# A change to a kernel

A Trainium2 kernel in Tile. Each change is traced through the code before it is run; then its result is given, and at the end why.

## The inputs

From the reference program:

~~~python
D_MODEL = 2048
BATCH = 1
SEQ = 128
DEPTH = 1
DEC_BATCH = 1
DEC_SEQ = 512
PAST_LEN = 256
GRID_W = 64
HEAD_DIM = 128
ATTN_WIDTH = D_MODEL // 2
NA_HEADS = ATTN_WIDTH // HEAD_DIM
POOL_WIDTH = D_MODEL - ATTN_WIDTH
POOL_GROUPS = 4
POOL_GROUP_WIDTH = POOL_WIDTH // POOL_GROUPS
POOL_WINDOWS = (2, 4, 8, 16)
MIX_WIDTH = ATTN_WIDTH + POOL_WIDTH
IN_WIDTH = 3 * ATTN_WIDTH + POOL_WIDTH
WIN_R_MAX = 8
WIN_C = 16
STRIP_C = 2 * WIN_C
Q_BLOCK = 128
D_FF = ((8 * D_MODEL + 3 * 256 - 1) // (3 * 256)) * 256
EPS = 1e-6
NEG = -1e30
kernel_name = "hybrid_natten_poolmix_flow_step"
_drawn_inputs = setup_inputs
def setup_inputs(seed: int = 0) -> dict:
    key = jax.random.key(seed)
    ks = jax.random.split(key, 24)
    f32 = jnp.float32
    def nrm(k, shape, scale):
        return jax.random.normal(k, shape, f32) * scale
    def gain(k, shape):
        return 1.0 + 0.05 * jax.random.normal(k, shape, f32)
    return {
        "x_prompt": nrm(ks[0], (BATCH, SEQ, D_MODEL), 1.0),
        "x_sample": nrm(ks[1], (DEC_BATCH, DEC_SEQ, D_MODEL), 1.0),
        "cache_k": nrm(ks[2], (DEC_BATCH, DEPTH, PAST_LEN, NA_HEADS, HEAD_DIM), 1.0),
        "cache_v": nrm(ks[3], (DEC_BATCH, DEPTH, PAST_LEN, NA_HEADS, HEAD_DIM), 1.0),
        "c": nrm(ks[4], (DEC_BATCH, D_MODEL), 1.0),
        "c_ctx": nrm(ks[5], (D_MODEL,), 1.0),
        "w_ada": nrm(ks[6], (DEPTH, D_MODEL, 6 * D_MODEL), 0.5 * D_MODEL ** -0.5),
        "b_ada": nrm(ks[7], (DEPTH, 6 * D_MODEL), 0.02),
        "norm1_g": gain(ks[8], (DEPTH, D_MODEL)),
        "w_in": nrm(ks[9], (DEPTH, D_MODEL, IN_WIDTH), D_MODEL ** -0.5),
        "q_norm_g": gain(ks[10], (DEPTH, HEAD_DIM)),
        "k_norm_g": gain(ks[11], (DEPTH, HEAD_DIM)),
        "rpb": nrm(ks[12], (DEPTH, NA_HEADS, 2 * WIN_R_MAX - 1, 2 * WIN_C - 1), 0.1),
        "w_pool": nrm(ks[13], (DEPTH, POOL_GROUPS, POOL_GROUP_WIDTH, POOL_GROUP_WIDTH), POOL_GROUP_WIDTH ** -0.5),
        "pool_scale": gain(ks[14], (DEPTH, POOL_WIDTH)),
        "out_norm_attn_g": gain(ks[15], (DEPTH, ATTN_WIDTH)),
        "out_norm_pool_g": gain(ks[16], (DEPTH, POOL_WIDTH)),
        "w_out": nrm(ks[17], (DEPTH, MIX_WIDTH, D_MODEL), MIX_WIDTH ** -0.5),
        "norm2_g": gain(ks[18], (DEPTH, D_MODEL)),
        "w_gate": nrm(ks[19], (DEPTH, D_MODEL, D_FF), D_MODEL ** -0.5),
        "w_up": nrm(ks[20], (DEPTH, D_MODEL, D_FF), D_MODEL ** -0.5),
        "w_down": nrm(ks[21], (DEPTH, D_FF, D_MODEL), D_FF ** -0.5),
    }
def setup_inputs(seed=0):
    import zlib
    import numpy as np
    out = dict(_drawn_inputs(seed))
    spreads = {}
    factors = {'q_norm_g': 7.568,
     'rpb': 7.637,
     'pool_scale': 5.6,
     'out_norm_attn_g': 5.533,
     'out_norm_pool_g': 5.673,
     'norm2_g': 4.224}
    for name, (base, spread) in spreads.items():
        noise = np.random.default_rng([zlib.crc32(name.encode()), seed]).standard_normal(out[name].shape)
        drawn = base * np.exp(spread * noise) if base else spread * noise
        out[name] = __import__('jax').numpy.asarray(drawn.astype(out[name].dtype))
    for name, factor in factors.items():
        out[name] = (out[name] * factor).astype(out[name].dtype)
    return out
~~~

## The kernel

This version passes the check below. Parts that the changes do not touch are left out, as marked.

~~~python
from contextlib import ExitStack
from types import SimpleNamespace
import concourse.bass as bass
import concourse.tile as tile
from concourse import mybir
from concourse.masks import make_identity
from concourse._compat import with_exitstack
F32 = mybir.dt.float32
F32R = mybir.dt.float32r
BF16 = mybir.dt.bfloat16
AF = mybir.ActivationFunctionType
ALU = mybir.AluOpType
AX = mybir.AxisListType
ENG = mybir.EngineType
PSUM = bass.MemoryType.PSUM
P = 128
D = 2048
NKT = D // P
NKP = NKT // 2
NT = 5
TOK = NT * P
HB = TOK // 2
HX = HB + 2
SMP = 512
HEADS = 8
DH = 128
AW = 1024
FF = 5632
NPAIR = FF // 256
# ... lines 30 to 35 left out
RPB_H = 15 * 31
RPB_PAD = 16
RW = 265
# ... lines 39 to 42 left out
def tile_hybrid_step(
# ... lines 44 to 52 left out
    w_ada: bass.AP,
# ... lines 54 to 61 left out
    y_prompt: bass.AP,
    y_sample: bass.AP,
    new_k: bass.AP,
    new_v: bass.AP,
):
# ... lines 67 to 71 left out
    def token_ap(sample, prompt, t, c0, cn):
        if t == NT - 1:
            return dram_ap(prompt, c0, [[D, P], [1, cn]])
        return dram_ap(sample, t * 16 * D + c0, [[D, 16], [GRID_W * D, ROWS], [1, cn]])
# ... lines 76 to 80 left out
    const = ctx.enter_context(tc.tile_pool(name="const", bufs=1))
    dram = ctx.enter_context(tc.tile_pool(name="dram", bufs=1, space=bass.MemoryType.DRAM))
    cp = ctx.enter_context(tc.tile_pool(name="cp", bufs=1, side="right", reuse_waits="tile"))
# ... lines 84 to 86 left out
    def c_tile(i):
        return cp.tile([P, 2 * HX], F32, tag=f"c{i}", name=f"c{i}", bufs=1)
    def quarters(tiles, w):
        return [t[:, h * w : h * w + w] for t in tiles for h in range(2)]
# ... lines 91 to 93 left out
    x2_s = dram.tile([NKT, P, TOK], F32, name="x2_s")
    c_s = dram.tile([P, NKT, 32], F32, name="c_s")
    x_s = dram.tile([NKT, P, TOK], F32, name="x_s")
    h2_s = dram.tile([NKT, P, TOK], F32, name="h2_s")
    yh_s = dram.tile([NPAIR, P, 7, HB], F32, name="yh_s")
    yl_s = dram.tile([NPAIR, P, 7, HB], F32, name="yl_s")
# ... lines 100 to 107 left out
    c4 = wp.tile([P, NKT, 32], F32, name="c4")
    nc.vector.memset(c4, 0.0)
    for s, v in ((0, V_C), (1, V_CC)):
        nc.scalar.activation(c4[:, :, s], vec[:, v : v + NKT], AF.Silu)
    nc.sync.dma_start(c_s, c4)
    gs = {1: const.tile([P, NKT, 2], F32, name="gs1"), 2: const.tile([P, NKT, 2], F32, name="gs2")}
    sh = {1: const.tile([P, NKT, 2], F32, name="sh1"), 2: const.tile([P, NKT, 2], F32, name="sh2")}
    gate_c = {2: const.tile([P, NKT, 2], F32, name="g1c"), 5: const.tile([P, NKT, 2], F32, name="g2c")}
    gk = const.tile([P, 2], F32, name="gk")
    nc.vector.tensor_scalar(gk[:, 0:1], vec[:, V_QG : V_QG + 1], DH**-0.5, None, op0=ALU.mult)
    nc.vector.tensor_tensor(gk[:, 1:2], gk[:, 0:1], vec[:, V_KG : V_KG + 1], op=ALU.mult)
    def rstd(out, ss, n, width):
        nc.vector.tensor_scalar(out, ss, 1.0 / width, EPS, op0=ALU.mult, op1=ALU.add)
        nc.gpsimd.tensor_tensor(out, out, nhalf[:, :n], op=ALU.pow)
    def load_k(w, k0, nk, c0, cn, raw):
        nc.sync.dma_start(
            raw.rearrange("p (k n) -> p k n", k=nk),
            w[k0 * P : (k0 + nk) * P, c0 : c0 + cn].rearrange("(k p) n -> p k n", p=P),
        )
        return raw
    def split(raw):
        hi = wp.tile([P, 512], F32R, tag="whi", name="whi", bufs=4)
        lo = wp.tile([P, 512], F32R, tag="wlo", name="wlo", bufs=4)
        nc.scalar.copy(hi, raw)
        nc.gpsimd.tensor_tensor(lo, raw, hi.bitcast(F32), op=ALU.subtract)
        return hi, lo
    def mm3(out, xhi, xlo, whi, wlo, first, last):
        mm(out, lhsT=xhi, rhs=whi, start=first, stop=False)
        mm(out, lhsT=xhi, rhs=wlo, start=False, stop=False)
        mm(out, lhsT=xlo, rhs=whi, start=False, stop=last)
    def finish_mod(which, k0, n, scale, shift, sh_vec, sc_vec):
        v_n = V_N1 if which == 1 else V_N2
        if scale is not None:
            bsc = vec[:, V_BADA + sc_vec * NKT + k0 :][:, :n].unsqueeze(2).broadcast_to([P, n, 2])
            gain = vec[:, v_n + k0 :][:, :n].unsqueeze(2).broadcast_to([P, n, 2])
            dst = gs[which][:, k0 : k0 + n, :]
            nc.vector.tensor_tensor(dst, scale, bsc, op=ALU.add)
            nc.vector.scalar_tensor_tensor(dst, dst, 1.0, gain, op0=ALU.add, op1=ALU.mult)
        if shift is not None:
            bsh = vec[:, V_BADA + sh_vec * NKT + k0 :][:, :n].unsqueeze(2).broadcast_to([P, n, 2])
            nc.vector.tensor_tensor(sh[which][:, k0 : k0 + n, :], shift, bsh, op=ALU.add)
    h_hi = [hp.tile([P, TOK], F32R, name=f"hhi{k}") for k in range(NKT)]
    h_lo = [hp.tile([P, TOK], F32R, name=f"hlo{k}") for k in range(NKT)]
    sp_cm, sp = pool("start")
    pp_cm, pp = pool("start_ps", space=PSUM)
    vacc = [[vc.tile([P, 512], F32, name=f"v{t}{vb}") for vb in range(2)] for t in range(NT)]
# ... lines 154 to 162 stand in the diff
                    w_ada[k * P : (k + nk) * P, c0 : c0 + m].rearrange("(k p) n -> p k n", p=P),
                )
            for kt in range(k, k + nk):
                j = kt % 4
                mm(
                    acc[32 * j : 32 * j + 32, 0 : 2 * m],
                    lhsT=c4[:, kt, :],
                    rhs=raw[:, kt - k, :],
                    start=kt < 4,
                    stop=kt >= NKT - 4,
                    tile_position=(0, 32 * j),
                )
            yield
        au = c_tile(2 + flip)
        nc.scalar.copy(au[:, 0 : 2 * m], acc[:, 0 : 2 * m])
        yield
        tr = pp.tile([P, 512], F32, tag="ada", name="tr", bufs=2)
        for q in range(2 * n):
            nc.tensor.transpose(tr[:, q * P : (q + 1) * P], au[:, q * P : (q + 1) * P], ident)
        red = sp.tile([P, 4, 2], F32, tag="red", name="red", bufs=2)
        nc.vector.tensor_reduce(
            red[:, 0 : 2 * n, :],
            tr[:, 0 : 2 * m].rearrange("p (c j s) -> p c s j", c=2 * n, j=4)[:, :, 0:2, :],
            axis=AX.X,
            op=ALU.add,
        )
        finish_mod(1, k0, n, red[:, 0:n, :], red[:, n : 2 * n, :], 0, 1)
    def turn(kt):
        ps_s = pp.tile([P, 512], F32, tag="tp", name="ps_s")
        ps_p = pp.tile([P, P], F32, tag="tq", name="ps_p")
        for t in range(4):
            nc.tensor.transpose(ps_s[:, t * P : (t + 1) * P], xn[t][:, kt * P : (kt + 1) * P], ident)
        nc.tensor.transpose(ps_p, xn[4][:, kt * P : (kt + 1) * P], ident)
        h = c_tile(kt % 2)[:, 0:TOK]
        hi, lo = h_hi[kt], h_lo[kt]
        for src, s, sl in ((ps_s, 0, slice(0, SMP)), (ps_p, 1, slice(SMP, TOK))):
            g, b = gs[1][:, kt, s : s + 1], sh[1][:, kt, s : s + 1]
            nc.scalar.activation(hi[:, sl], src, AF.Identity, bias=b, scale=g)
            nc.vector.tensor_scalar(h[:, sl], src, g, b, op0=ALU.mult, op1=ALU.add)
        nc.gpsimd.tensor_tensor(lo, h, hi.bitcast(F32), op=ALU.subtract)
    starts = [(0, 1), (1, 1)] + [(k, 2) for k in range(2, NKT, 2)]
    done = [0]
    def ada_stream():
        for b, block in enumerate(starts):
            yield from ada_start(*block, b % 2)
            done[0] = b + 1
    stream = ada_stream()
    def ada_until(b):
        while done[0] < b:
            next(stream, None)
    xn = []
    for t in range(NT):
        xn.append(sp.tile([P, D], F32, name=f"x{t}"))
        nc.sync.dma_start(xn[t], token_ap(x_sample, x_prompt, t, 0, D))
    ada_until(1)
    ss1 = sp.tile([P, NT], F32, name="ss1")
    rs1 = sp.tile([P, NT], F32, name="rs1")
    for t, xt in enumerate(xn):
        junk = wp.tile([P, 1024], F32, tag="raw", name="junk", bufs=3).bitcast(BF16)
        nc.scalar.activation(junk, xt, AF.Square, accum_out=ss1[:, t : t + 1])
        rstd(rs1[:, t : t + 1], ss1[:, t : t + 1], 1, D)
        nc.vector.tensor_scalar(xt, xt, rs1[:, t : t + 1], None, op0=ALU.mult)
    def store_v(vb):
        col = slice(vb * 512, vb * 512 + 512)
        for t in range(NT):
            nc.sync.dma_start(v_s[t * P : (t + 1) * P, col], vacc[t][vb])
# ... lines 229 to 235 stand in the diff
    IN_BLOCKS = [(3 * AW + 256 * i, 2 * HEADS + 2 * i) for i in range(4)]
    for i in range(4):
        IN_BLOCKS += [(256 * i, 2 * i), (AW + 256 * i, HEADS + 2 * i)]
    OUT_K = (4, 5, 6, 7, 0, 1, 2, 3)
    steps = [pair_of(w_in, i, c0) for c0, _ in IN_BLOCKS for i in range(NKP)]
    steps += [pair_of(w_out, i, j * 256) for j in range(8) for i in OUT_K]
    steps += [pair_of(w, i, q * 256) for q in range(NPAIR) for w in (w_gate, w_up) for i in range(NKP)]
    steps += [pair_of(w_down, p, j * 256) for p0, p1 in GROUPS for j in range(8) for p in range(p0, p1)]
    raws, xs = {}, {}
    fetched, summed = set(), set()
    def places(f, a, b):
        v = f[:, a, :]
        part, inner = list(v.ap)
        stride = f[:, 1, :].offset - f[:, 0, :].offset
        return bass.AP(tensor=v.tensor, offset=v.offset, ap=[part, [(b - a) * stride, 2], inner])
    def fetch(s):
        if s < len(steps) and s not in fetched:
            fetched.add(s)
            raws[s] = f = gu.tile([P, 8, P], F32, tag="wf", name="wf", bufs=3)
            nc.sync.dma_start(f[:, 4:8, :].rearrange("p s n -> p (s n)").rearrange("p (k n) -> p k n", k=2), steps[s])
    def sums(s, eng=nc.gpsimd):
        if s < len(steps) and s not in summed:
            summed.add(s)
            f = raws[s]
            tt = lambda o, a, b, op: eng.tensor_tensor(o, a, b, op=op)
            tt(f[:, 0, :], f[:, 7, :], f[:, 5, :], ALU.add)
            tt(f[:, 1, :], f[:, 0, :], f[:, 6, :], ALU.subtract)
            tt(f[:, 2:4, :], places(f, 6, 4), places(f, 7, 1), ALU.subtract)
    def x_hi(s):
        if s in raws and s not in xs:
            hi = gu.tile([P, 7, P], F32R, tag="xhi", name="xhi", bufs=3)
            lo = gu.tile([P, 7, P], F32R, tag="xlo", name="xlo", bufs=3)
            nc.scalar.copy(hi, raws[s][:, 0:7, :])
            xs[s] = hi, lo
    def x_lo(s, eng=nc.vector):
        if s in raws:
            f, (hi, lo) = raws.pop(s), xs[s]
            eng.tensor_tensor(lo, f[:, 0:7, :], hi.bitcast(F32), op=ALU.subtract)
# ... lines 274 to 279 left out
    def y_sum(y, i, eng):
        if y[0] is None:
            s_next[0] += 1
            y[0] = sum_pools[s_next[0] % len(sum_pools)].tile(list(y[1].shape), F32, tag="S", name="S", bufs=1)
        s, g = y
        tt = lambda o, a, b: eng.tensor_tensor(o, a, b, op=ALU.subtract)
# ... lines 286 to 291 left out
    def split_given(y, op, hi=True, lo=True, eng=nc.vector):
        _, g = y
        if hi:
            nc.scalar.copy(op[0][:, 4:7, :], g[:, 0:3, :])
        if lo:
            eng.tensor_tensor(op[1][:, 4:7, :], g[:, 0:3, :], op[0][:, 4:7, :].bitcast(F32), op=ALU.subtract)
    def split_sums(y, op, hi=True, lo=True, eng=nc.vector, part=slice(0, 4)):
        s, _ = y
        if hi:
            nc.scalar.copy(op[0][:, 0:4, :], s)
        if lo:
            eng.tensor_tensor(op[1][:, part, :], s[:, part, :], op[0][:, part, :].bitcast(F32), op=ALU.subtract)
# ... lines 304 to 306 left out
    def at(s, fn, *args):
        jobs.setdefault(s, []).append((fn, args))
    now = [0]
    def banks(w, n=7):
        return [psum.tile([P, HX], F32, tag="p", name="pp", bufs=7)[:, 0:w] for _ in range(n)]
    def products(ps, x, y, first, last, order):
        for n in order:
            b, (i, j) = ps[n], PRODUCTS[n]
            mm(b, lhsT=x[0][:, i, :], rhs=y[j][0], start=first, stop=False)
            mm(b, lhsT=x[0][:, i, :], rhs=y[j][1], start=False, stop=False)
            mm(b, lhsT=x[1][:, i, :], rhs=y[j][0], start=False, stop=last)
    def combine(ps, c):
        p1, p6, p5, p7, p3, p4, p2 = ps
        add = lambda o, a, b: nc.vector.tensor_tensor(o, a, b, op=ALU.add)
        nc.scalar.copy(c[0], p1)
        add(c[3], c[0], p6)
        add(c[1], c[3], p5)
        add(c[2], c[3], p7)
        add(c[3], c[2], p5)
        add(c[1], c[1], p3)
        add(c[2], c[2], p4)
        add(c[0], c[0], p2)
    def step(ps, y, first, out, order=range(7)):
        s = now[0]
        now[0] = s + 1
# ... lines 332 to 335 left out
        for fn, args in jobs.pop((s, 0), ()):
            fn(*args)
        products(ps, xs.pop(s), y, first, out is not None, order)
# ... lines 339 to 341 left out
        for fn, args in jobs.pop((s, 1), ()):
# ... lines 343 to 346 left out
    plan, makers, held = [], {}, {}
    E = {"DVE": nc.vector, "Pool": nc.gpsimd}
# ... lines 349 to 352 left out
    def op(eng, dur, key, fn, after=(), uses=(), lat=0.0):
# ... lines 354 to 362 left out
    def issue(begin=None, window=0.25):
# ... lines 364 to 366 left out
        while plan:
            ready = []
            for o in plan:
# ... lines 370 to 381 left out
                _, t, eng = min(
# ... lines 383 to 386 left out
            first = min(r[0] for r in ready)
            t, o, wanted, eng, dur = min((r for r in ready if r[0] <= first + window), key=lambda r: r[1].key)
# ... lines 389 to 400 left out
    def dma(key, kb, pairs, after=(), uses=()):
# ... lines 402 to 406 left out
    def on(names, key, n, fn, after=(), uses=(), copy=False):
# ... lines 408 to 412 left out
    def copy_to(e, out, src, scale=None):
# ... lines 414 to 457 left out
    def take(key, g, s, after=()):
        got = op("none", 0.0, key, lambda: None, (*taken, *after), (g,))
        taken[:] = [op("none", 0.0, key, lambda: None, (got,), (s,))]
        return got
# ... lines 462 to 468 left out
    def plan_split(key, y, g, s, w, get, given, summed):
        hi_g = on("ACT", key, 3 * w, lambda e: split_given(y(), get(), lo=False), given, (g,))
        lo_g = on("DVE Pool", key, 3 * w, lambda e: split_given(y(), get(), hi=False, eng=E[e]), (hi_g,), (g,))
        hi_s = on("ACT", key, 4 * w, lambda e: split_sums(y(), get(), lo=False), summed, (s, g))
        out = [lo_g]
        for part in (slice(0, 2), slice(2, 4)):
            out.append(
                on(
# ... lines 477 to 479 left out
                    lambda e, part=part: split_sums(y(), get(), hi=False, eng=E[e], part=part),
# ... lines 481 to 486 left out
    def plan_h(i, key):
        g, s = place("f"), place("f")
        y = lambda: (four(s, HB), four(g, HB))
        def join(e, j):
            d = g.tile[:, 2 * j * HB : 2 * j * HB + TOK]
            kt = 2 * i + j
            E[e].tensor_tensor(d, h_hi[kt].bitcast(F32), h_lo[kt].bitcast(F32), op=ALU.add)
        got = take(key, g, s)
        joined = [on("DVE Pool", key, TOK, lambda e, j=j: join(e, j), (got,), (g,)) for j in range(2)]
        summed = plan_y_sums(key, y, g, s, HB, joined)
        def hi(e):
            t_tiles[i] = [tl.tile([P, 3, HB], F32R, name=f"t{n}{i}") for n in ("hi", "lo")]
            nc.scalar.copy(h_hi[2 * i + 1][:, HB:TOK], four(s, HB)[:, 0, :])
            nc.scalar.copy(t_tiles[i][0], four(s, HB)[:, 1:4, :])
        def lo(e, part):
            if part == 0:
# ... lines 503 to 506 left out
        his = on("ACT", key, 4 * HB, hi, summed, (s,))
        return [
            on("DVE Pool", key, n, lambda e, part=part: lo(e, part), (his,), (s,)) for part, n in ((0, HB), (1, 3 * HB))
        ]
    def h_operand(i):
        out = []
        for h, t in zip((h_hi, h_lo), t_tiles[i]):
            even, odd = h[2 * i], h[2 * i + 1]
            out.append([odd[:, HB:TOK], t[:, 0, :], t[:, 1, :], t[:, 2, :], even[:, 0:HB], even[:, HB:TOK], odd[:, 0:HB]])
        return list(zip(*out))
    turn(0)
    for b, (k0, n) in enumerate(starts):
        more = b + 1 < len(starts)
        if not more:
            close(sp_cm)
            gu = ctx.enter_context(tc.tile_pool(name="gu", bufs=1, side="right", reuse_waits="tile"))
# ... lines 523 to 526 left out
        for vb in range(2):
            raw = load_k(w_in, k0, n, 2 * AW + vb * 512, 512, wp.tile([P, 1024], F32, tag="raw", name="raw", bufs=3)[:, 0 : n * 512])
            ws = [split(raw[:, i * 512 : i * 512 + 512]) for i in range(n)]
            for t in range(NT):
# ... lines 531 to 537 left out
                else:
                    nc.vector.tensor_tensor(dst, ps, dst, op=ALU.add)
                if b:
                    next(stream, None)
# ... lines 542 to 553 left out
    ps_cm, psum = pool("in_ps", space=PSUM)
    def ada_end(v, n, tr, red):
        nc.vector.tensor_reduce(
            red, tr.rearrange("p (c j s) -> p c s j", c=4, j=4)[:, :, 0:2, :], axis=AX.X, op=ALU.add
        )
        if v == 4:
            finish_mod(2, 4 * n, 4, red, None, 3, 4)
        elif v == 3:
            finish_mod(2, 4 * n, 4, None, red, 3, 4)
# ... lines 563 to 609 stand in the diff
    def drain(gen):
        for _ in gen:
            pass
    ADA = [(2, n) for n in range(4)] + [(4, n) for n in range(4)] + [(3, n) for n in range(4)]
    ADA_IN = 8
    def store_in(c, tile0):
        for i in range(2):
            nc.sync.dma_start(p_s[tile0 + i], c[i][:, 0:TOK])
    kind("f", 4, lambda i: fp.tile([P, 4 * HB], F32, tag=f"f{i}", name=f"f{i}", bufs=1))
    ready = [plan_h(i, 2.83 * i - 8) for i in range(NKP)]
    fetch(3)
    plan_first()
    group = plan_steps(NKP, 0.0, HB, h_operand, lambda i: ready[i], EARLY_FIRST)
    issue(window=0.1)
    for b, (_, tile0) in enumerate(IN_BLOCKS):
        c = [c_tile(2 * (b % 2) + n) for n in range(2)]
        if b == 0:
# ... lines 627 to 639 stand in the diff
            drain(ada)
            close(ad_cm)
            f_cm, fpl = pool("fa", side="right")
            early_cm, early = pool("early", side="right")
    close(tl_cm)
    close(hp_cm)
    close(ps_cm)
    hopA = ctx.enter_context(tc.tile_pool(name="hopA", bufs=1, reuse_waits="tile"))
    ssa = hopA.tile([P, NT, HEADS], F32, name="ssa")
    small = hopA.tile([P, 64], F32, name="small")
    def slot_tile(i, part, dtype):
        hop = hopA if i < 4 else hopB
        return hop.tile([P, 7 * HX], dtype, tag=f"{part}{i}", name=f"y{part}{i}", bufs=1)
    def slot(i, w):
        return [slot_tile(i, n, F32R)[:, 0 : 7 * w].rearrange("p (s n) -> p s n", s=7) for n in ("hi", "lo")]
    att_cm, att = pool("att")
    ps_cm, psum = pool("att_ps", space=PSUM)
    LEAD = 10.0
    att_kinds = set()
    def sb_kind(name, shape, n):
        att_kinds.add(name)
        kind(name, n, lambda i: att.tile(shape, F32, tag=f"{name}{i}", name=f"{name}{i}", bufs=1), LEAD)
    for name, shape, n in (
# ... lines 663 to 675 left out
        ("at", [P, NT, DH], 2),
# ... lines 677 to 679 left out
        ("red", [P, 4, 2], 2),
    ):
        sb_kind(name, shape, n)
    kind("f", 3, lambda i: fpl.tile([P, 4 * HX], F32, tag=f"f{i}", name=f"f{i}", bufs=1))
    for name in ("q", "k"):
        held[name][0] = 0.0
        makers[name] = lambda i, name=name: (att if i else early).tile(
            [P, TOK], F32, tag=f"{name}{i}", name=f"{name}{i}", bufs=1
        )
    for name, n in (("s", 2), ("tp", 2), ("o", 1), ("x", 3), ("y", 0)):
        att_kinds.add(name)
        kind(name, n, lambda i, name=name: psum.tile([P, 512], F32, tag=f"{name}{i}", name=name, bufs=1), LEAD)
    cmask = att.tile([P, 4, 256], F32, name="cmask")
    kgb = att.tile([P, DH], F32, name="kgb")
    def act(key, n, fn, after=(), uses=()):
        return on("ACT", key, n, lambda e: fn(), after, uses)
    def dve(key, n, fn, after=(), uses=()):
        return on("DVE", key, n, lambda e: fn(), after, uses)
    def affine(out, ss, width):
        nc.vector.tensor_scalar(out, ss, 1.0 / width, EPS, op0=ALU.mult, op1=ALU.add)
    def power(out, n):
        nc.gpsimd.tensor_tensor(out, out, nhalf[:, :n], op=ALU.pow)
    def rows_of(cols, diag, eng=nc.vector):
        eng.tensor_tensor(
# ... lines 704 to 706 left out
            op=ALU.mult,
# ... lines 708 to 712 left out
    UNIT = 3.4
# ... lines 714 to 719 left out
    def plan_head(h):
        hc = slice(h * DH, (h + 1) * DH)
        key = UNIT * (NT * h - 4)
        b = SimpleNamespace(**{n: place(n) for n in ("q", "k", "ck", "rt", "v", "ckT", "diag", "kn", "kp", "at", "aT", "r")})
        early = key - UNIT * 6
        k_in = dma(early, 330, lambda: [(b.k.tile, p_s[HEADS + h])], (), (b.k,))
        q_in = dma(early, 330, lambda: [(b.q.tile, p_s[h])], (), (b.q,))
        first = RPB_PAD + h * RPB_H + 7 * 31 + 15 - 16 + RW - 1
        rt_in = dma(
            early, 136, lambda: [(b.rt.tile, dram_ap(rpb, rpb.shape[0] - 1 - first, [[1, 16], [31, 8], [1, RW]]))], (), (b.rt,)
        )
        ck_in = dma(early, 131, lambda: [(b.ck.tile, cache_k[:, hc].rearrange("(c p) d -> p c d", p=P))], (), (b.ck,))
# ... lines 732 to 744 left out
        for n, (src, src_in) in enumerate(((b.k, k_in), (b.q, q_in))):
# ... lines 746 to 768 left out
        for c0, c1 in CUTS:
# ... lines 770 to 816 left out
        for t in range(NT):
# ... lines 818 to 823 left out
            if t < 4:
                def bias(e, t=t, bm=bm):
# ... lines 826 to 863 left out
            ex = act(
                key,
                n + 180,
                lambda s=s, pr=pr, st=st, n=n, rq=rq: nc.scalar.activation(
# ... lines 868 to 870 left out
                    bias=st.tile[:, 0:1],
                    scale=rq(),
# ... lines 873 to 920 left out
        for c0, c1 in CUTS:
# ... lines 922 to 939 left out
    zt = [slot_tile(3, "hi", F32), slot_tile(3, "lo", F32), slot_tile(2, "hi", F32)]
    z = [zt[e // 3][:, e % 3 * TOK : (e % 3 + 1) * TOK] for e in range(8)]
    sqs = zt[2][:, 2 * TOK : 3 * TOK]
    sqz = slot_tile(2, "lo", F32)
    work = [[slot_tile(i, n, F32) for n in ("hi", "lo")] for i in range(2)]
    kind("wk", 2, lambda i: work[i], LEAD)
    SH = EXT + EXP
    def plan_features(e, key):
# ... lines 948 to 953 left out
        loaded = dma(
# ... lines 955 to 973 left out
        def edges(name):
            eng = E[name]
# ... lines 976 to 983 left out
        for m in range(1, g + 2):
            halo = sum(2 ** (l - 2) for l in range(m + 1, g + 2))
            back, fore = (1, 0) if m == 1 else (2 ** (m - 2), 2 ** (m - 2))
            for c0, cn, unit, base, o0 in ((8, GRID_W, ROWS, 0, 0), (8, P, 1, EXT, SMP)):
                lo, hi = base + (c0 - halo) * unit, base + (c0 + cn + halo) * unit
# ... lines 989 to 998 left out
    def plan_pooling(key, step):
        added = None
        z_done, all_mm = {}, []
        for g in range(4):
# ... lines 1003 to 1005 left out
            for et in range(2):
                e = 2 * g + et
                scale = vec[:, V_PS + e : V_PS + e + 1]
# ... lines 1009 to 1056 left out
    def plan_row(key, ss_of, out_cols, diag, bank, after, uses, n=AW):
# ... lines 1058 to 1062 left out
        for c0, c1 in CUTS:
# ... lines 1064 to 1080 left out
    def once(make):
        got = []
# ... lines 1083 to 1087 left out
    def plan_operands(key, added, z_done, all_mm):
# ... lines 1089 to 1094 left out
        def scale(i, j, f):
# ... lines 1096 to 1099 left out
        scaled, pairs = {}, []
        for i in range(4):
            g, s = place("f"), place("f")
            y = lambda g=g, s=s: (four(s, HB), four(g, HB))
            got = take(key + i, g, s, rows)
# ... lines 1105 to 1120 left out
    def plan_attention_row(key):
        ss = small[:, 32 : 32 + NT]
        total = dve(key, 60, lambda: nc.vector.tensor_reduce(ss, ssa, axis=AX.X, op=ALU.add), added_up)
        diag = once(lambda: c_tile(0)[:, 0:TOK])
        return plan_row(key, lambda: ss, r_att, diag, "x", (total,), ())
    def plan_attention_operands(key, switch, hold, rows):
        out = []
        for i in range(4):
# ... lines 1129 to 1131 left out
            got = take(k - 8, g, s, added_up[-1:])
            loaded = dma(
# ... lines 1134 to 1136 left out
                (got, *a_stored[2 * i : 2 * i + 2]),
                (g,),
            )
            def scale(e, j, g=g):
                d = g.tile[:, 2 * j * HB : 2 * j * HB + TOK]
                E[e].tensor_tensor(d, d, hold.row, op=ALU.mult)
            scaled = [on("DVE Pool", k, TOK, lambda e, j=j, f=scale: f(e, j), (loaded, *rows), (g,)) for j in range(2)]
# ... lines 1144 to 1150 left out
    kind("xi", 1, lambda i: c_tile(1)[:, 0:512])
    kind("xo", 1, lambda i: c_tile(3)[:, 0:512], LEAD + 9)
    def plan_x(t, n, key, bank="x", after=()):
        xi, xo, x = place("xi"), place("xo"), place(bank)
        loaded = dma(key - 6, 262, lambda: [(xi.tile, token_ap(x_sample, x_prompt, t, n * 512, 512))], after, (xi,))
# ... lines 1156 to 1158 left out
        turned = op("PE", 4 * TURN, key, turn_x, (loaded,), (xi, x))
# ... lines 1160 to 1179 left out
    def one_bank(n=512):
        return psum.tile([P, 512], F32, tag="x", name="x", bufs=1)[:, 0:n]
    def to_output():
        nonlocal hopB, psum
# ... lines 1184 to 1187 left out
        ff_cm, psum = pool("ff_ps", space=PSUM)
# ... lines 1189 to 1192 left out
    kind("b", 1, lambda i: one_bank())
# ... lines 1194 to 1200 left out
    c = [c_tile(q) for q in range(2)]
    combine(group.ps, quarters(c, HB))
# ... lines 1203 to 1209 left out
    def x2_add(j, c, q):
        kt = 2 * j + q
        for s, sl in ((0, slice(0, SMP)), (1, slice(SMP, TOK))):
            nc.vector.scalar_tensor_tensor(
                c[q][:, sl], c[q][:, sl], gate_c[2][:, kt, s : s + 1], xo.xT[:, q, sl], op0=ALU.mult, op1=ALU.add
            )
    def x2_block(j, c):
        for q in range(2):
            x2_add(j, c, q)
            nc.sync.dma_start(x2_s[2 * j + q], c[q][:, 0:TOK])
        for q in range(2):
            if j == 0 and q == 0:
                xo.sumsq = c_tile(2)[:, 0:TOK]
                nc.scalar.activation(xo.sumsq, c[q][:, 0:TOK], AF.Square)
            else:
                nc.scalar.activation(xo.xT[:, q, :], c[q][:, 0:TOK], AF.Square)
                nc.gpsimd.tensor_tensor(xo.sumsq, xo.sumsq, xo.xT[:, q, :], op=ALU.add)
    def h2_block(j, c):
        for q in range(2):
            kt = 2 * j + q
            for s, sl in ((0, slice(0, SMP)), (1, slice(SMP, TOK))):
                nc.scalar.activation(c[q][:, sl], c[q][:, sl], AF.Copy, scale=gs[2][:, kt, s : s + 1])
            nc.sync.dma_start(h2_s[kt], c[q][:, 0:TOK])
    x_load(0)
# ... lines 1234 to 1240 stand in the diff
            c = [c_tile(q) for q in range(2)] if n == NKP - 1 else None
            step(ps, both(yslot[n]), n == 0, c and quarters(c, HB))
            if j == 1 and n == 2:
                x2_block(0, cs0)
            if j == 1 and n == 4:
# ... lines 1246 to 1252 stand in the diff
    drain(ada)
    for fn, args in jobs.pop((now[0], 0)):
        fn(*args)
    r_col = small[:, 15:20]
    h2_op = {}
    def plan_h2(i, key, stored, clear):
        g, s = place("f"), place("f")
        y = lambda: (four(s, HX), four(g, HX))
        from_x2 = i >= 6
        def load():
            out = []
            for j in range(2):
                src = (x2_s if from_x2 else h2_s)[2 * i + j].rearrange("p (h n) -> p h n", h=2)
                out.append((four(g, HX)[:, 2 * j : 2 * j + 2, 0:HB], src))
            return out
        def scale(e, j):
            kt = 2 * i + j
            for h, c0, c1, s in ((0, 0, HB, 0), (1, 0, SMP - HB, 0), (1, SMP - HB, HB, 1)):
                part = four(g, HX)[:, 2 * j + h, c0:c1]
                copy_to(e, part, part, gs[2][:, kt, s : s + 1])
        def shift(e):
            cols = sh[2][:, 2 * i : 2 * i + 2, :].rearrange("p k s -> p (k s)")
            copy_to(e, four(g, HX)[:, :, HB:HX], cols.unsqueeze(2).broadcast_to([P, 4, 2]))
        got = take(key - 6, g, s)
        loaded = dma(key - 6, 660, load, (got, *stored), (g,))
        scaled = [loaded, on("ACT DVE", key - 6, 20, shift, (got,), (g,), True)]
        if from_x2:
            scaled += [on("ACT DVE", key, TOK + 400, lambda e, j=j: scale(e, j), (loaded,), (g,), True) for j in range(2)]
        summed = plan_y_sums(key, y, g, s, HX, scaled)
        def get():
            if i not in h2_op:
                h2_op[i] = slot(i, HX)
            return h2_op[i]
        return plan_split(key, y, g, s, HX, get, (*scaled, clear), (*summed, clear))
    kind("f", 3, lambda i: fpl.tile([P, 4 * HX], F32, tag=f"f{i}", name=f"f{i}", bufs=1))
    kind("b", 1, lambda i: one_bank())
# ... lines 1289 to 1292 left out
    def combine7():
        hold7.c = [c_tile(q) for q in range(2)]
        combine(last_w.ps, quarters(hold7.c, HB))
    comb = op("DVE", 2.9, T_BLK, combine7, (last_w.ops[-1],))
    stored, squared = [], []
    for q in range(2):
        added = dve(T_BLK, TOK, lambda q=q: x2_add(7, hold7.c, q), (comb, x_got))
        stored.append(dma(T_BLK, 330, lambda q=q: [(x2_s[14 + q], hold7.c[q][:, 0:TOK])], (added,)))
        sq = on("ACT Pool", T_BLK, TOK, lambda e, q=q: square(e, xo.xT[:, q, :], hold7.c[q][:, 0:TOK]), (added,))
        squared.append(
            on(
# ... lines 1304 to 1306 left out
                lambda e, q=q: E[e].tensor_tensor(xo.sumsq, xo.sumsq, xo.xT[:, q, :], op=ALU.add),
# ... lines 1308 to 1313 left out
    h2_first, rows_used[:] = None, []
    hold_rho, rho_done = plan_row(
        T_BLK + 8, lambda: st()[:, :, 0], r_col, lambda: xo.xT[:, 0, :], "b", (norm_sums,), (b0,), D
    )
    h2_ready = []
    for i in range(NKP):
        h2_ready.append(plan_h2(i, T_BLK + 2.83 * i - 16, stored if i == 7 else (), last_w.ops[i]))
    WEIGHT.update(DVE=0.7, ACT=0.3)
# ... lines 1322 to 1333 stand in the diff
            return [(0, HB, cols[q])]
        return [(0, SMP - HB, cols[q - 1]), (SMP - HB, HB, cols[q])]
    def scale_rho(t):
        for tile_ in t:
            v = tile_.rearrange("p (h n) -> p h n", h=2)[:, :, 0:HB]
            nc.vector.tensor_tensor(v, v, xo.rho.rearrange("p (h n) -> p h n", h=2), op=ALU.mult)
    def gate(t, part):
        for q, cq in list(enumerate(quarters(t, HX)))[2 * part : 2 * part + 2]:
            for c0, c1, b in halves(t, q):
                nc.scalar.activation(cq[:, c0:c1], cq[:, c0:c1], AF.Silu, bias=b)
    def pair_view(t):
        return t.rearrange("p (h n) -> p h n", h=2)[:, :, 0:HB]
    def f_sums(sg, c):
        g = [q[:, 0:HB] for q in quarters(c, HX)]
        t = [q[:, 0:HB] for q in quarters(sg, HX)]
# ... lines 1349 to 1351 left out
        sub(t[2], g[1], g[3])
        sub(t[3], g[0], t[1])
    def f_split(pair, first, blocks):
        yh = rhop.tile([P, 4, HB], F32R, tag="yh", name="yh", bufs=1)
        n = 0
        for v in blocks:
            w = v.shape[1]
            hi = yh[:, n : n + w, :]
# ... lines 1360 to 1371 stand in the diff
        f_split(pair, 4, [pair_view(c[0]), pair_view(c[1])[:, 0:1, :]])
    ready, loading = {}, {}
    def y_load(p, part):
        if part == 0:
            loading[p] = slot(p % YB, HB)
            ready[p] = both(loading[p])
        to, src = loading[p][part // 2], (yh_s, yl_s)[part // 2]
        c0, c1 = ((0, 4), (4, 7))[part % 2]
# ... lines 1380 to 1388 stand in the diff
            if pair == 0 and up == 1:
                close(xt_cm)
                close(f_cm)
                rho_cm, rhop = pool("rho")
                rho = rhop.tile([P, TOK], F32, name="rho")
# ... lines 1394 to 1400 stand in the diff
                c = [c_tile(q) for q in range(2)]
                combine(first_ff.ps, quarters(c, HX))
            else:
                ps = banks(HX)
                for n in range(NKP):
# ... lines 1406 to 1418 stand in the diff
                at((now[0], 1), gate, sg, 0)
                at((now[0] + 1, 1), gate, sg, 1)
        if pair == NPAIR - 2:
            drain(ada_gen)
            ada_gen = None
    acc = []
# ... lines 1425 to 1449 stand in the diff
        else:
            tr = psum.tile([P, HX], F32, tag="p", name="ytr", bufs=7)[:, 0 : 256 * len(js)]
        for q in range(2 * len(js)):
            src = acc[2 * js[q // 2] + q % 2][:, t * P : (t + 1) * P]
            nc.tensor.transpose(tr[:, q * P : (q + 1) * P], src, ident)
        return tr
    rooms = [0]
# ... lines 1457 to 1468 stand in the diff
            tr = turn_y((j,), t, "p", 7)
            if t % 2:
                nc.scalar.copy(r3[:, t, :], tr)
            else:
                nc.vector.tensor_copy(r3[:, t, :], tr)
            nc.sync.dma_start(token_ap(y_sample, y_prompt, t, j * 256, 256), r3[:, t, :])
    for gi, (p0, p1) in enumerate(GROUPS):
        n = p1 - p0
        base = now[0]
        last_group = gi == len(GROUPS) - 1
# ... lines 1479 to 1516 stand in the diff
def _constants():
    import numpy as np
    order = np.array([r * GRID_W + c for c in range(GRID_W) for r in range(ROWS)])
    mask = np.full((P, 4, 256), -1e30, np.float32)
    for cb in range(4):
        cols = np.repeat(np.arange(32) + KEY_COL[cb], ROWS)
        for jj in range(16):
            st = min(max(cb * 16 + jj - WIN_C // 2, 0), GRID_W - WIN_C)
# ... lines 1525 to 1529 left out
    for g, w in enumerate(POOL_WINDOWS):
# ... lines 1531 to 1533 left out
def kernel(**inputs):
# ... lines 1535 to 1545 left out
    given = [
        ("x_prompt", i["x_prompt"].reshape(P, D)),
        ("x_sample", i["x_sample"].reshape(SMP, D)),
# ... lines 1549 to 1553 left out
        ("w_ada", i["w_ada"][0]),
# ... lines 1555 to 1565 left out
    for name, a in given:
        a = np.ascontiguousarray(a)
        arrays[f"in_{name}_dram"] = a
        args.append(nc.dram_tensor(f"in_{name}_dram", a.shape, mybir.dt.from_np(a.dtype), kind="ExternalInput").ap())
    flat = [(P, D), (SMP, D), (P, AW), (P, AW)]
    for k, (shape, dtype) in enumerate(_OUTS):
        args.append(nc.dram_tensor(f"out_{k}_dram", flat[k], mybir.dt.from_np(np.dtype(dtype)), kind="ExternalOutput").ap())
# ... lines 1573 to 1575 left out
    return tuple(r.results[0][f"out_{k}_dram"].reshape(shape) for k, (shape, _) in enumerate(_OUTS))
~~~

## The check

Each version is built for the chip and then run in the instruction-level simulator with its race detector on. The run must end, and the outputs must be finite and agree with the reference within bounds. A version can fail by a data race, a semaphore race, a deadlock, NaN or inf, wrong values, a read of memory that it has not written, or a refusal by the build. The simulator fills memory that was never written with NaN and refuses most reads of bytes that still belong to an earlier tile. Tile gives a tile its slot at its first write; tiles of one tag take their slots in the order in which the code first writes them, while other ready work may be reordered; a deadlock over slots is found when the kernel is built.

## Change 1, to the kernel above

~~~diff
--- before.py
+++ after.py
@@ -154,9 +154,10 @@
     def ada_start(k0, n, flip):
         m = n * P
         acc = pp.tile([P, 512], F32, tag="ada", name="acc", bufs=2)
-        nk = 4 // n
+        nk = 4
         for k in range(0, NKT, nk):
-            raw = sp.tile([P, nk, 2 * m], F32, tag="araw", name="araw", bufs=5)
+            raw = sp.tile([P, 8 * 2 * P], F32, tag="araw", name="araw", bufs=3)[:, 0 : nk * 2 * m]
+            raw = raw.rearrange("p (k n) -> p k n", k=nk)
             for half, c0 in ((0, D + k0 * P), (1, k0 * P)):
                 nc.sync.dma_start(
                     raw[:, :, half * m : half * m + m],
@@ -229,7 +230,7 @@
         nc.sync.dma_start(new_v[:, col], vacc[4][vb])
     PRODUCTS = ((6, 6), (1, 1), (0, 0), (2, 2), (3, 5), (5, 3), (4, 4))
     EARLY_FIRST = (0, 4, 6, 1, 2, 3, 5)
-    GROUPS = ((0, 4), (4, 8), (8, 13), (13, 18), (18, 22))
+    GROUPS = ((0, 3), (3, 7), (7, 12), (12, 17), (17, 22))
     YB = 7
     def pair_of(w, i, c0):
         return w[2 * i * P : (2 * i + 2) * P, c0 : c0 + 256].rearrange("(k p) n -> p k n", p=P)
@@ -563,47 +564,57 @@
         else:
             bias = vec[:, V_BADA + v * NKT + 4 * n :][:, :4].unsqueeze(2).broadcast_to([P, 4, 2])
             nc.vector.tensor_tensor(gate_c[v][:, 4 * n : 4 * n + 4, :], red, bias, op=ALU.add)
-    def ada_stream2(units, apool, nk, bank, shared=None, bufs=4):
-        flat = [(u, k) for u in range(len(units)) for k in range(0, NKT, nk)]
+    def ada_stream2(units, rooms, nset, rest, bank, red_pool, red_bufs):
+        flat = [(u, k) for u in range(len(units)) for k in range(0, NKT, 4)]
         loaded = {}
         def load(a):
             if a < len(flat):
                 (v, n), k = units[flat[a][0]], flat[a][1]
-                raw = shared(a % bufs)[:, 0 : nk * 512] if shared else apool.tile([P, nk * 512], F32, tag="araw", name="araw", bufs=bufs)
-                loaded[a] = load_k(w_ada, k, nk, v * D + n * 512, 512, raw)
-        rest = shared(bufs) if shared else apool.tile([P, 1024], F32, name="rest")
+                loaded[a] = got = rooms(a % nset)
+                c0 = v * D + n * 512
+                if isinstance(got, list):
+                    for i, r in enumerate(got):
+                        nc.sync.dma_start(r, w_ada[(k + i) * P : (k + i + 1) * P, c0 : c0 + 512])
+                else:
+                    load_k(w_ada, k, 4, c0, 512, got)
+                    loaded[a] = [got[:, i * 512 : i * 512 + 512] for i in range(4)]
         c4 = rest[:, 0:512].rearrange("p (k s) -> p k s", k=NKT)
         sb = rest[:, 512:1024]
         nc.sync.dma_start(c4, c_s)
-        for a in range(bufs - 1):
+        for a in range(nset):
             load(a)
-        yield
+        yield False
         for a, (u, k) in enumerate(flat):
             v, n = units[u]
             if k == 0:
                 acc = bank()
-            load(a + bufs - 1)
             raw = loaded.pop(a)
-            for i in range(nk):
-                kt = k + i
-                j = kt % 4
+            for i in range(4):
                 mm(
-                    acc[32 * j : 32 * j + 32, :],
-                    lhsT=c4[:, kt, :],
-                    rhs=raw[:, i * 512 : i * 512 + 512],
-                    start=kt < 4,
-                    stop=kt >= NKT - 4,
-                    tile_position=(0, 32 * j),
+                    acc[32 * i : 32 * i + 32, :],
+                    lhsT=c4[:, k + i, :],
+                    rhs=raw[i],
+                    start=k == 0,
+                    stop=k == NKT - 4,
+                    tile_position=(0, 32 * i),
                 )
-            if k == NKT - nk:
+            load(a + nset)
+            if k == NKT - 4:
                 nc.scalar.copy(sb, acc)
-                yield
+                yield True
                 tr = bank()
                 for q in range(4):
                     nc.tensor.transpose(tr[:, q * P : (q + 1) * P], sb[:, q * P : (q + 1) * P], ident)
-                red = hopA.tile([P, 4, 2], F32, tag="red2", name="red2", bufs=1) if shared else apool.tile([P, 4, 2], F32, tag="red2", name="red2", bufs=2)
+                red = red_pool.tile([P, 4, 2], F32, tag="red2", name="red2", bufs=red_bufs)
                 ada_end(v, n, tr, red)
-            yield
+            yield False
+    def ada_pool(units, apool, nset, bank):
+        rooms = lambda i: apool.tile([P, 2048], F32, tag="araw", name="araw", bufs=nset)
+        return ada_stream2(units, rooms, nset, apool.tile([P, 1024], F32, name="rest"), bank, apool, 2)
+    def run_at(gen, due):
+        if due or asked[0]:
+            asked[0] = next(gen, None)
+    asked = [False]
     def run(gen, n=1):
         for _ in range(n):
             next(gen, None)
@@ -627,13 +638,13 @@
             combine(group.ps, quarters(c, HB))
             close(fp_cm)
             ad_cm, ad = pool("ada", side="right")
-            ada = ada_stream2(ADA[:ADA_IN], ad, 2, lambda: psum.tile([P, 512], F32, tag="x", name="x", bufs=1))
+            ada = ada_pool(ADA[:ADA_IN], ad, 2, lambda: psum.tile([P, 512], F32, tag="x", name="x", bufs=1))
         else:
             ps = banks(HB)
             for i in range(NKP):
                 step(ps, h_operand(i), i == 0, quarters(c, HB) if i == NKP - 1 else None)
                 if b > 1 or i > 2:
-                    run(ada)
+                    run_at(ada, i % 2 == 0)
         if b < len(IN_BLOCKS) - 1:
             at((now[0], 0), store_in, c, tile0)
         if b == len(IN_BLOCKS) - 2:
@@ -1234,7 +1245,8 @@
     fa_tile = lambda i: fpl.tile([P, 4 * HX], F32, tag=f"f{i}", name=f"f{i}", bufs=1)
     fa = [fa_tile(i) for i in range(3)]
     ada_rooms = [fa[i][:, h * 512 : h * 512 + 512] for i in range(2) for h in range(2)] + fa[2:]
-    ada = ada_stream2(ADA[8:], None, 1, one_bank, lambda i: ada_rooms[i], 4)
+    ada = ada_stream2(ADA[8:], lambda i: ada_rooms[0:4], 1, ada_rooms[4], one_bank, hopA, 1)
+    run(ada)
     for j in range(1, 7):
         ps = banks(HB)
         for n in range(NKP):
@@ -1246,7 +1258,7 @@
                 h2_block(0, cs0)
             if n == 3:
                 x_load(j)
-            run(ada, 1 + n % 2)
+            run_at(ada, n % 2 == 0)
         at((now[0], 0), x2_block, j, c)
         if j < 6:
             at((now[0] + 2, 0), h2_block, j, c)
@@ -1322,12 +1334,13 @@
     first_ff = plan_steps(NKP, T_BLK, HX, lambda i: both(h2_op[i]), lambda i: h2_ready[i], EARLY_FIRST, (comb,))
     issue(window=0.1)
     xo.rho = hold_rho.row
+    def add_shift(t):
+        for q, cq in enumerate(quarters(t, HX)):
+            for c0, c1, b in halves(t, q):
+                nc.scalar.activation(cq[:, c0:c1], cq[:, c0:c1], AF.Identity, bias=b)
     def times(t, sg):
-        for q, (cq, bq) in enumerate(zip(quarters(t, HX), quarters(sg, HX))):
-            for c0, c1, b in halves(t, q):
-                nc.vector.scalar_tensor_tensor(
-                    cq[:, c0:c1], cq[:, c0:c1], b, bq[:, c0:c1], op0=ALU.add, op1=ALU.mult
-                )
+        for a, b in zip(t, sg):
+            nc.vector.tensor_tensor(pair_view(a), pair_view(a), pair_view(b), op=ALU.mult)
     def halves(t, q):
         cols = [c[:, HB : HB + 1] for c in quarters(t, HX)]
         if q % 2 == 0:
@@ -1360,12 +1373,14 @@
             nc.scalar.copy(hi, v)
             nc.vector.tensor_tensor(v, v, hi.bitcast(F32), op=ALU.subtract)
             n += w
-        nc.sync.dma_start(yh_s[pair][:, first : first + n, :], yh[:, 0:n, :].bitcast(F32))
-        n = first
-        for v in blocks:
-            w = v.shape[1]
-            nc.sync.dma_start(yl_s[pair][:, n : n + w, :], v)
-            n += w
+        def store():
+            nc.sync.dma_start(yh_s[pair][:, first : first + n, :], yh[:, 0:n, :].bitcast(F32))
+            m = first
+            for v in blocks:
+                w = v.shape[1]
+                nc.sync.dma_start(yl_s[pair][:, m : m + w, :], v)
+                m += w
+        at((now[0], 1), store)
     def split_f_sums(sg, pair):
         f_split(pair, 0, [pair_view(t) for t in sg])
     def split_f_given(c, pair):
@@ -1380,9 +1395,10 @@
         nc.sync.dma_start(to[:, c0:c1, :].bitcast(F32), src[p][:, c0:c1, :])
     f0 = now[0] - NKP
     last_up = f0 + 8 * (2 * NPAIR - 1)
-    for p in range(GROUPS[0][1]):
-        for part in range(4):
-            at((last_up + p, 1), y_load, p, part)
+    def late_loads(first, pairs):
+        for i, (p, part) in enumerate((p, part) for p in pairs for part in range(4)):
+            at((first + 1 + 2 * i // 3, 1), y_load, p, part)
+    late_loads(last_up, range(GROUPS[0][1]))
     ada_gen = None
     for pair in range(NPAIR):
         for up in range(2):
@@ -1394,7 +1410,7 @@
                 nc.scalar.copy(rho, xo.rho)
                 xo.rho = rho
                 ad_cm, ad = pool("ada3", side="right")
-                ada_gen = ada_stream2([(5, n) for n in range(4)], ad, 1, one_bank)
+                ada_gen = ada_pool([(5, n) for n in range(4)], ad, 1, one_bank)
             if pair == NPAIR - 1 and up == 0:
                 close(ad_cm)
             if pair + up == 0:
@@ -1406,13 +1422,14 @@
                     c = [c_tile(2 * up + q) for q in range(2)] if n == NKP - 1 else None
                     step(ps, both(h2_op[n]), n == 0, c and quarters(c, HX))
                     if ada_gen is not None:
-                        run(ada_gen)
+                        run_at(ada_gen, n % 4 == 0)
             if up:
                 at((now[0], 0), scale_rho, c)
+                at((now[0], 1), add_shift, c)
                 at((now[0] + 1, 0), times, c, sg)
                 at((now[0] + 2, 0), f_sums, sg, c)
                 at((now[0] + 3, 0), split_f_sums, sg, pair)
-                at((now[0] + 5, 0), split_f_given, c, pair)
+                at((now[0] + 6, 0), split_f_given, c, pair)
             else:
                 sg = c
                 at((now[0], 0), scale_rho, sg)
@@ -1425,25 +1442,17 @@
     for n in ("hi", "lo"):
         y = slot_tile(7, n, F32)
         acc += [y[:, q * TOK : (q + 1) * TOK] for q in range(3)]
-    def accumulate(gi, j, c):
+    def start_sum(j):
+        for kt in (2 * j, 2 * j + 1):
+            nc.sync.dma_start(acc[kt], x2_s[kt])
+    def accumulate(j, c):
         for q in range(2):
             kt = 2 * j + q
             for s, sl in ((0, slice(0, SMP)), (1, slice(SMP, TOK))):
-                g = gate_c[5][:, kt, s : s + 1]
                 a = acc[kt][:, sl]
-                if gi == 0:
-                    nc.scalar.activation(a, a, AF.Copy, scale=g)
-                else:
-                    nc.vector.scalar_tensor_tensor(a, c[q][:, sl], g, a, op0=ALU.mult, op1=ALU.add)
-    x2_in = {}
-    def load_x2(j):
-        x2_in[j] = t = slot_tile(1, ("hi", "lo")[j % 2], F32)[:, 0 : 2 * TOK].rearrange("p (k n) -> p k n", k=2)
-        for q in range(2):
-            nc.sync.dma_start(t[:, q, :], x2_s[2 * j + q])
-    def add_x2(j):
-        t = x2_in.pop(j)
-        for q, eng in ((0, nc.vector), (1, nc.gpsimd if j < 7 else nc.vector)):
-            eng.tensor_tensor(acc[2 * j + q], acc[2 * j + q], t[:, q, :], op=ALU.add)
+                nc.vector.scalar_tensor_tensor(
+                    a, c[q][:, sl], gate_c[5][:, kt, s : s + 1], a, op0=ALU.mult, op1=ALU.add
+                )
     def turn_y(js, t, tag, bufs):
         if tag == "x":
             tr = one_bank(256 * len(js))
@@ -1457,12 +1466,13 @@
     def room():
         rooms[0] += 1
         i = rooms[0] % 4
-        return slot_tile(2 + i // 2, ("hi", "lo")[i % 2], F32)[:, 0 : 4 * HB]
+        free = [n for n in range(YB) if n not in [p % YB for p in range(*GROUPS[-1])]]
+        return slot_tile(free[i // 2], ("hi", "lo")[i % 2], F32)[:, 0 : 4 * HB]
     def finish(j, t):
         tr = turn_y((j, j + 1), t, "x", 1)
         yt = room()[:, 0:512]
         nc.scalar.copy(yt, tr)
-        nc.sync.dma_start(token_ap(y_sample, y_prompt, t, j * 256, 512), yt)
+        nc.scalar.dma_start(token_ap(y_sample, y_prompt, t, j * 256, 512), yt)
     def finish_end(j):
         r3 = room().rearrange("p (t n) -> p t n", t=NT)
         for t in range(NT):
@@ -1479,38 +1489,40 @@
         if not last_group:
             q0, q1 = GROUPS[gi + 1]
             early = YB - n
-            for q in range(q1 - q0):
+            for q in range(min(early, q1 - q0)):
                 for part in range(4):
-                    s = base + 1 + 2 * (4 * q + part) if q < early else base + 7 * n + q - early
-                    at((s, 1), y_load, q0 + q, part)
+                    at((base + 1 + 2 * (4 * q + part) * n // 5, 1), y_load, q0 + q, part)
+            late_loads(base + 7 * n, range(q0 + early, q1))
         for j in range(8):
-            if gi == 0 and j == 2:
+            if gi == 0 and j == 3:
                 close(rho_cm)
                 dn_cm, dn = pool("dn")
                 for i in range(8):
                     acc.append(dn.tile([P, TOK], F32, name=f"acc{i}"))
-            if gi == 0 and j == 5:
-                acc += [c_tile(i)[:, 0:TOK] for i in range(2)]
-            if last_group:
-                load_x2(j)
+                for i in (2, 3, 4):
+                    at((now[0], 1), start_sum, i)
+            if gi == 0 and j in (0, 1):
+                at((now[0], 1), start_sum, j)
+            if gi == 0 and j > 3:
+                if j == 5:
+                    acc += [c_tile(i)[:, 0:TOK] for i in range(2)]
+                if j + 1 < 8:
+                    at((now[0], 1), start_sum, j + 1)
             spare = [one_bank(HB)] if (gi * 8 + j) % 2 and not last_group else []
             ps = spare + banks(HB, 7 - len(spare))
             for p in range(p0, p1):
                 if p == p1 - 1:
-                    c = acc[2 * j : 2 * j + 2] if gi == 0 else [c_tile(2 + q)[:, 0:TOK] for q in range(2)]
+                    c = acc[4:6] if gi + j == 0 else [c_tile(2 + q)[:, 0:TOK] for q in range(2)]
                     step(ps, ready[p], p == p0, quarters(c, HB))
                 else:
                     step(ps, ready[p], p == p0, None)
             if not last_group or j < 7:
-                at((now[0], 0), accumulate, gi, j, c)
-                if last_group:
-                    at((now[0], 0), add_x2, j)
+                at((now[0], 0), accumulate, j, c)
             if last_group and j % 2 and j < 7:
                 for t in range(NT):
-                    at((now[0] + 1 + t, 1), finish, j - 1, t)
+                    at((now[0] + 2 + t, 1), finish, j - 1, t)
     finish_end(6)
-    accumulate(gi, 7, c)
-    add_x2(7)
+    accumulate(7, c)
     finish_end(7)
     close(dn_cm)
 _OUTS = [((1, 128, 2048), "float32"), ((1, 512, 2048), "float32"), ((1, 1, 128, 8, 128), "float32"), ((1, 1, 128, 8, 128), "float32")]
~~~

### Trace

1. The hunks, in order.
 - `ada_start`: `nk = 4`; tag `araw` becomes 3 × 8 KiB instead of 5 × 4 KiB.
 - `GROUPS` becomes sizes 3, 4, 5, 5, 5 over `YB = 7` slots.
 - `ada_stream2`: rooms, `nset`, four matmuls per load, `yield True/False`; new `ada_pool`, `run_at`, `asked`.
 - In-projection and out-projection loops call `run_at`; the second stream has four `fa` rooms and `fa[2]` as `rest`.
 - `add_shift` is new; `times` is a plain product.
 - `f_split` defers its stores; `late_loads` is new; `split_f_given` moves from +5 to +6.
 - `start_sum` loads x2 into `acc`; `accumulate` always adds; `load_x2`/`add_x2` go; `room`, `finish` and the load schedule change.
 - Group loop: `close(rho_cm)` moves to j == 3, and `c` for group 0 becomes `acc[4:6]` or `c_tile(2 + q)`.

2. `ada_start`. For n = 1, `nk*2*m` = 4·256 = 1024; for n = 2, 4·512 = 2048, the tile's width. The loop makes four trips, kt = 0..15, j = kt % 4, start on kt < 4, stop on kt ≥ 12. Each j owns one 32-partition quadrant, so `start` clears only that quadrant's bits. The stream has fewer yields, so it ends no later than before. Growth is 4 KiB in a pool whose total cannot be formed.

3. `ada_stream2`. With nset = 2, loads 0 and 1 are issued first, and load(a + 2) follows the matmuls of a, whose room it reuses. With nset = 1, `ada_rooms[0:4]` is reloaded after the four matmuls that read it; the accesses are to tiles Tile tracks. `ada_rooms[4]` is `fa[2]`, 4·322 = 1288 floats, and `rest` needs 1024. c4 is loaded before the first matmul by `nc.sync.dma_start(c4, c_s)`. `run_at` can only delay work, and `drain` completes each stream.

4. `add_shift` and `times`. `scale_rho` runs at (now, 0), `add_shift` at (now, 1), `times` at (now+1, 0). The bias columns sit at HB, outside the 0:HB that `scale_rho` and `add_shift` write. (u + b)·silu is formed as before. Operands are SBUF fp32, legal on ACT and DVE.

5. Deferred stores. `step` sets `now[0] = s + 1` before it runs jobs (s, 0), so a store asked for in step s lands at (s+1, 1). For the last pair, with B the first down step: sums split at B+3, stored at B+4; given split at B+6, stored at B+7. `close(rho_cm)` at j == 3 happens with now = B+9. The stores precede the close.

6. Load schedule. `late_loads(last_up, 0..2)`: i = 0 gives last_up+1, i = 11 gives last_up+8 = B; pair 2 is read at B+2. Group 0 loads pairs 3..6 into slots 3..6, the last at B+1+18, before B+24. Group 1 to 2: pairs 10, 11 (slots 3, 4) load from base+29 and base+31, after their last reads at base+28 and base+29. Groups 2 to 3 and 3 to 4: slots 0, 1, 2 and 5, 6, 0 load from base+36, 38, 41, after reads at base+35, 36, 37; the last load, base+43, precedes its use at base+44. `room` in the last group: slots used are 3, 4, 5, 6, 0, leaving 1 and 2, idle since group 3.

7. Does `c_tile(2 + q)` in group 0 collide with the last pair's `c`, also tiles 2 and 3? At j = 1 the new tiles are written by `combine` in step B+5, while `split_f_given` on the old ones is written in the code at B+6 and its stores at B+7. The new first write must wait for those reads. They depend only on `times`, `f_sums`, and the `yh` slot freed by the B+4 store; none needs the j = 1 combine or its PSUM banks. No cycle appears, since ready work may be taken ahead. A build deadlock stays possible but is not shown.

8. Is each `acc[kt]` holding x2 before its `accumulate`? Group 0, n = 3.
 - j = 0: `start_sum(0)` at (B, 1); accumulate at (B+3, 0). In order. `combine` uses `acc[4:6]` as scratch.
 - j = 1: `start_sum(1)` at (B+3, 1); accumulate at (B+6, 0). In order.
 - j = 2: steps B+6..B+8, no `start_sum`. After them now = B+9, and `at((now[0], 0), accumulate, j, c)` files accumulate(2) at (B+9, 0).
 - j = 3: now is still B+9, and `for i in (2, 3, 4): at((now[0], 1), start_sum, i)` files start_sum(2) at (B+9, 1).

 In step B+9, `jobs.pop((s, 0), ())` runs first, then `products`, then `jobs.pop((s, 1), ())`. So accumulate(2) executes `a = c*g + a` on `acc[4]`, `acc[5]`, which hold block 0's scratch product, and then start_sum(2) overwrites both with `x2_s[4]`, `x2_s[5]`. Tile keeps that program order as a write after a write.

9. Consequence. The final block 2, output columns 512..767, equals x2 plus the contributions of pairs 3..21. Pairs 0..2 are lost, 3 of 22. The bytes read are finite and written, so neither NaN nor an unwritten read arises. With `norm2_g` scaled by 4.224, hidden values are large and the gate is of order tenths, so the missing part is a substantial fraction of the feed-forward term.

10. Remaining blocks. accumulate(3) is at B+12 after start_sum(3) at B+9. j = 4, 5, 6 start 5, 6, 7; `acc` has 14 entries after `dn`, and 16 from j = 5. start_sum(7) at (B+18, 1) precedes accumulate(7). `finish` at now+2+t follows accumulate at (now, 0); an output DMA on the ACT queue is HWDGE, as the Trainium skill's DMA page lists.

11. Weighing. The lost group-0 sum of block 2 happens on every schedule and raises no error of its own. The tile wait of step 7 could only stop the build if the scheduler could not take the later reads first. The forecast is a run that ends with finite outputs, wrong in columns 512..767.

Verdict before the run: it gives wrong values (chance of passing: 4 in 100).

### Result

The version deadlocked.

~~~text
DeadlockException: Deadlock detected!
Tile c2_22195 (needed by I-22223, InstTensorCopy from kernel.py::322) is waiting for a slot of tag 'c2' (without tag= or offset=, a tile's tag is its name) of pool 'cp' (bufs=1); all of that tag's slots are held by c2_21942.
Tile pp_22239 (needed by I-22266, InstMatmult from kernel.py::316) is waiting for a slot of tag 'p' of pool 'ff_ps' (bufs=7); all of that tag's slots are held by pp_22113, pp_22114, pp_22115, pp_22116, pp_22117, pp_22118, pp_22238.
Tile wf_22245 (needed by I-22246, InstDMACopy from kernel.py::256) is waiting for a slot of tag 'wf' (without tag= or offset=, a tile's tag is its name) of pool 'gu' (bufs=3); all of that tag's slots are held by wf_22119, wf_22161, wf_22197.
If the tiles on a line above must be live at the same time, raise bufs= for their tag or give some of them another tag.
  line 1585, in kernel: with tile.TileContext(nc) as tc:
~~~

## Trying a fix

The copy `nc.scalar.copy(c[0], p1)` of a `combine` waits for `c2`, held by c2_21942: the last pair's `c`. With three pairs in group 0, block 1 combines in step B+5 (B the first down step) into `c_tile(2 + q)`. The old tile's last users come later in the code: `split_f_given` at B+6, its stores at (B+7, 1). Six `p` banks, pp_22113 to pp_22118, stay with block 1, so block 2's pp_22239 waits too; wf_22245 waits as well. Step 7 saw this order and wrongly cleared it. The new `c = acc[4:6] if gi + j == 0` line set it off. Block 1 needs scratch already free: `acc[4:6]` is, after `accumulate` at B+3. Step 8's separate fault requires `start_sum(2)` at (B+6, 1), after block 1's reads and before B+9.

~~~diff
--- before.py
+++ after.py
@@ -1500,7 +1500,7 @@
                 for i in range(8):
                     acc.append(dn.tile([P, TOK], F32, name=f"acc{i}"))
-                for i in (2, 3, 4):
+                for i in (3, 4):
                     at((now[0], 1), start_sum, i)
-            if gi == 0 and j in (0, 1):
+            if gi == 0 and j in (0, 1, 2):
                 at((now[0], 1), start_sum, j)
             if gi == 0 and j > 3:
@@ -1513,5 +1513,5 @@
             for p in range(p0, p1):
                 if p == p1 - 1:
-                    c = acc[4:6] if gi + j == 0 else [c_tile(2 + q)[:, 0:TOK] for q in range(2)]
+                    c = acc[4:6] if gi == 0 and j < 2 else [c_tile(2 + q)[:, 0:TOK] for q in range(2)]
                     step(ps, ready[p], p == p0, quarters(c, HB))
                 else:
~~~

Block 1 no longer asks for `c2` or `c3`. Block 2 asks in step B+8, after the old stores at (B+7, 1). `acc[4:6]` serves blocks 0 and 1 in turn, then takes x2 at (B+6, 1), before block 2 accumulates at B+9. No tile or space is added. The remaining risk is a later fault that this deadlock hid, in the left-out parts, the slot loads or the stores; the printed order shows none. Chance of passing: 84 in 100.

The patched version passed the check.

The build now completes and the outputs agree, so both faults are gone, though no run tested the move of `start_sum(2)` alone, and the patched version was not run on a chip. The patch cures the deadlock; in exchange block 1's `combine` must wait for block 0's `accumulate` to read `acc[4:6]`. By the printed order block 1 could instead use `c_tile(0)` and `c_tile(1)`, whose last stores are coded at (B+4, 1); that version was not run.

## Why change 1 failed

A tile of a `bufs=1` tag gets its slot only after the old tile's last use. When those uses are coded after the new first write, neither that write, by its place in its engine's queue order, nor anything between that depends on it may hold them back. Before the change group 0 combined into `acc[2 * j : 2 * j + 2]`.

The second rule: a load that fills an accumulator must be coded before the addition into it, since Tile keeps the written order.

On a chip. The build stops while the instructions are being ordered, so no program exists and nothing reaches a chip.

The trace in hindsight. Step 7 stood at the right place and closed it wrongly: "none needs the j = 1 combine or its PSUM banks". It followed only the late readers' own inputs and their `yh` slot, and assumed that those readers could be taken ahead. It did not list what is written between `combine` at B+5 and the store at (B+7, 1): likely the `wf` load of step B+6, on the stores' own `nc.sync` queue, and matmuls needing banks held until that `combine`. The edge that holds the readers back is not printed; queue order is likely.

Step 11 therefore ranked the faults wrongly, since the build stops first. Step 8's second fault stands in the code, but its wrong values were not run. The patched version lacks it: `if gi == 0 and j in (0, 1, 2):` puts start_sum(2) at (B+6, 1), after accumulate(1) at (B+6, 0).

To carry over. When a change moves a result into a `bufs=1` tag or defers the old tile's readers, compare the step of the new first write with the step of the last old read, deferred DMA stores included. If the write is coded first, look for banks, load slots and queue positions between them that depend on that write before calling it free of a cycle.
